# A change to a kernel

A Trainium2 kernel in Tile. Each change is traced through the code before it is run; then its result is given, and at the end why.

## The inputs

From the reference program:

~~~python
D_MODEL = 1024
BATCH = 1
SEQ = 512
DEPTH = 1
CHUNK = 64
EPS = 1e-6
A_HEADS = 8
A_DK = 128
A_DV = 256
CONV_W = 4
B_HEADS = 4
B_DK = 256
B_DV = 512
ROPE_BASE = 10000.0
D_FF = 4 * D_MODEL
A_QK = A_HEADS * A_DK
A_V = A_HEADS * A_DV
B_QK = B_HEADS * B_DK
B_V = B_HEADS * B_DV
IN_SIZES = (A_QK, A_QK, A_V, A_V, A_HEADS, A_HEADS, B_QK, B_QK, B_V, B_V, D_MODEL, D_MODEL)
D_IN = sum(IN_SIZES)
kernel_name = "hybrid_gdn_retention_sandwich_block"
_drawn_inputs = setup_inputs
def setup_inputs(seed: int = 0) -> dict:
    key = jax.random.key(seed)
    ks = jax.random.split(key, 16)
    L = DEPTH
    def nrm(k, shape, fan_in):
        return jax.random.normal(k, shape, jnp.float32) * fan_in ** -0.5
    def gain(k, shape):
        return 1.0 + 0.05 * jax.random.normal(k, shape, jnp.float32)
    x = jax.random.normal(ks[0], (BATCH, SEQ, D_MODEL), jnp.float32)
    dt = jnp.exp(jax.random.uniform(ks[8], (L, A_HEADS), jnp.float32,
                                    minval=math.log(1e-3), maxval=math.log(1e-1)))
    dt_bias = dt + jnp.log(-jnp.expm1(-dt))
    a_log = jnp.log(jax.random.uniform(ks[9], (L, A_HEADS), jnp.float32, minval=1.0, maxval=16.0))
    return {
        "x": x,
        "norm_mix_pre": gain(ks[1], (L, D_MODEL)),
        "norm_mix_post": gain(ks[2], (L, D_MODEL)),
        "norm_mlp_pre": gain(ks[3], (L, D_MODEL)),
        "norm_mlp_post": gain(ks[4], (L, D_MODEL)),
        "w_in": nrm(ks[5], (L, D_MODEL, D_IN), D_MODEL),
        "conv_a": nrm(ks[6], (L, CONV_W, 2 * A_QK + A_V), CONV_W),
        "a_log": a_log,
        "dt_bias": dt_bias,
        "norm_a": gain(ks[7], (L, A_DV)),
        "norm_b": gain(ks[10], (L, B_V)),
        "w_br_a": nrm(ks[11], (L, A_V, D_MODEL), A_V),
        "w_br_b": nrm(ks[12], (L, B_V, D_MODEL), B_V),
        "w_out": nrm(ks[13], (L, D_MODEL, D_MODEL), D_MODEL),
        "w_up": nrm(ks[14], (L, D_MODEL, D_FF), D_MODEL),
        "w_down": nrm(ks[15], (L, D_FF, D_MODEL), D_FF),
    }
def setup_inputs(seed=0):
    import zlib
    import numpy as np
    out = dict(_drawn_inputs(seed))
    spreads = {}
    factors = {}
    for name, (base, spread) in spreads.items():
        noise = np.random.default_rng([zlib.crc32(name.encode()), seed]).standard_normal(out[name].shape)
        drawn = base * np.exp(spread * noise) if base else spread * noise
        out[name] = __import__('jax').numpy.asarray(drawn.astype(out[name].dtype))
    for name, factor in factors.items():
        out[name] = (out[name] * factor).astype(out[name].dtype)
    return out
~~~

## The kernel

This version passes the check below. Parts that the changes do not touch are left out, as marked.

~~~python
import itertools
from contextlib import ExitStack
import numpy as np
import concourse.bass as bass
import concourse.tile as tile
from concourse import mybir
from concourse._compat import with_exitstack
F32 = mybir.dt.float32
F32R = mybir.dt.float32r
I32 = mybir.dt.int32
BF16 = mybir.dt.bfloat16
AF = mybir.ActivationFunctionType
ALU = mybir.AluOpType
PSUM = bass.MemoryType.PSUM
DRAM = bass.MemoryType.DRAM
P = 128
T = 512
D = 1024
# ... lines 19 to 22 left out
OFF_GA, OFF_GBR = 12304, 13328
# ... lines 24 to 26 left out
def shape_constants():
# ... lines 28 to 36 left out
    same = (s // 64) == (t // 64)
    past = (s // 64) < (t // 64)
    dist = np.where(same, np.abs(t - s), t - s).astype(np.float64)
    dec = []
# ... lines 41 to 43 left out
    decay = np.stack(dec).astype(np.float32)
# ... lines 45 to 50 left out
def hybrid_block_kernel(ctx: ExitStack, tc: tile.TileContext, a: dict, out: bass.AP):
    nc = tc.nc
    x_d = a["x"][0]
    w_in = a["w_in"][0]
    w_br = [a["w_br_a"][0], a["w_br_b"][0]]
    w_out, w_up, w_down = a["w_out"][0], a["w_up"][0], a["w_down"][0]
    cp = ctx.enter_context(tc.tile_pool(name="cp", bufs=1))
    ring = ctx.enter_context(tc.tile_pool(name="ring", bufs=3))
    raw_pools = [(ring, "raw")]
    loads = itertools.count()
    trickle = []
    later_copies = [24]
    ahead = [200]
    marks = []
    act = ctx.enter_context(tc.tile_pool(name="act", bufs=2))
    sm = ctx.enter_context(tc.tile_pool(name="sm", bufs=2))
    psm = ctx.enter_context(tc.tile_pool(name="psm", bufs=4, space=PSUM))
    psx = ctx.enter_context(tc.tile_pool(name="psx", bufs=4, space=PSUM))
    dr = ctx.enter_context(tc.tile_pool(name="dr", bufs=2, space=DRAM))
    def mm3(ps, lhs, rhs, first, last):
        lh, ll = lhs
        rh, rl = rhs
        nc.tensor.matmul(ps, lh, rh, start=first, stop=False)
        nc.tensor.matmul(ps, lh, rl, start=False, stop=False)
        nc.tensor.matmul(ps, ll, rh, start=False, stop=last)
    def weights(src, k0, nk, c0, ncols, keep=None, paced=True):
        n = nk * ncols
        i = next(loads)
        pool, tag = raw_pools[i % len(raw_pools)]
        raw = pool.tile([P, 1024], F32, tag=tag, name="raw", bufs=2)
        load = nc.sync.dma_start(
            raw[:, :n].rearrange("p (k c) -> p k c", k=nk),
            src[k0 * P : (k0 + nk) * P, c0 : c0 + ncols].rearrange("(k p) c -> p k c", p=P),
        )
        if paced and i >= 13 and len(trickle) > later_copies[0]:
            copy_block(load)
        with ExitStack() as behind:
            for mark in marks if i < 9 else ():
                behind.enter_context(tc.issue_after(mark.ins))
            return split_weights(raw, n, nk, keep, ahead[0] if i >= 6 else 0)
    def copy_block(load):
        sums, part, k = trickle.pop(0)
        with tc.issue_after(load.ins):
            sums.copy(part, k)
    def split_weights(raw, n, nk, keep=None, ahead=200):
        if keep is None:
            hi = ring.tile([P, 1024], F32R, tag="whi", name="whi")
# ... lines 98 to 107 left out
    class BlockSums:
        def __init__(self, src, c1, c2, tag):
            def block(kh, c):
                return src[4 * kh * P : 4 * (kh + 1) * P, c : c + 512].rearrange("(k p) c -> p k c", p=P)
            self.w12, self.first = block(0, c2), [block(0, c1), block(0, c1), block(1, c2), block(1, c1)]
            self.t = [dr.tile([P, 4, 512], F32, tag=f"{tag}{i}", name="sums", bufs=1) for i in range(4)]
            trickle.extend((self, i, k) for i in (2, 1, 3, 0) for k in (0, 2))
        def copy(self, i, k):
            nc.sync.dma_start(self.t[i][:, k : k + 2, :], self.first[i][:, k : k + 2, :])
        def adds(self):
            for i, k in ((2, 0), (1, 0), (3, 0), (2, 2), (1, 2), (3, 2), (0, 0), (0, 2)):
                src = (self.w12, self.t[2], self.w12, self.t[1])[i]
                yield self.t[i][:, k : k + 2, :], src[:, k : k + 2, :]
        def weights(self, i, ks):
            return block_weights(self.t[i - 1][:, 2 * ks : 2 * ks + 2, :])
    def block_weights(block):
        n = next(loads)
        pool, tag = raw_pools[n % len(raw_pools)]
# ... lines 126 to 142 stand in the diff
        nc.vector.tensor_tensor(a22, a21, a22, ALU.subtract)
# ... lines 144 to 150 stand in the diff
    def bank(pool):
        if pool is psx:
            return [psx.tile([P, T], F32, tag="dl", name="dl", bufs=3) for _ in range(2)]
        return [psm.tile([P, T], F32, tag="mm", name="mm") for _ in range(2)]
    def block_products(src, sums, product):
# ... lines 156 to 162 left out
    def seven(src, c1, c2, sums, product, temp, out):
# ... lines 164 to 208 left out
    def feature_major(src, xs, c0, ncols, kts, krow0=0):
        nf = ncols // P
        pss = [psm.tile([P, xs[0].shape[2]], F32, tag="mm", name="mm") for _ in range(nf)]
        step = 1024 // ncols
        for k0 in range(0, kts, step):
            wh, wl = weights(src, krow0 + k0, step, c0, ncols)
            for f in range(nf):
                fs = slice(f * P, (f + 1) * P)
                for kk in range(step):
                    kt = k0 + kk
                    mm3(
                        pss[f],
                        (wh[:, kk, fs], wl[:, kk, fs]),
                        (xs[0][:, kt, :], xs[1][:, kt, :]),
                        kt == 0,
                        kt == kts - 1,
                    )
        return pss
    def token_major(src, lhs, c0, kts, krow0=0):
        pss = [psm.tile([P, T], F32, tag="mm", name="mm") for _ in range(4)]
        for k0 in range(0, kts, 2):
            wh, wl = weights(src, krow0 + k0, 2, c0, 512)
            for t in range(4):
                tt = slice(t * P, (t + 1) * P)
                for kk in range(2):
                    kt = k0 + kk
                    mm3(
                        pss[t],
                        [x[:, tt] for x in lhs(kt)],
                        (wh[:, kk, :], wl[:, kk, :]),
                        kt == 0,
                        kt == kts - 1,
                    )
        return pss
# ... lines 243 to 250 left out
        for _ in range(3):
# ... lines 252 to 256 left out
        nc.scalar.activation(hi, ps, AF.Copy, scale=scale)
# ... lines 258 to 265 left out
    def transpose(ps, src):
        nc.tensor.transpose(ps, src, ident)
    xs = [act.tile([P, 8, T], F32R, tag="actT", name="actT") for _ in range(2)]
# ... lines 269 to 283 left out
    def rows_to_features(xn, t, dst):
        tt = slice(t * P, (t + 1) * P)
        for half in range(2):
            ps = psx.tile([P, 4, P], F32, tag="dl", name="tr", bufs=3)
            for kk in range(4):
                k = half * 4 + kk
                transpose(ps[:, kk, :], xn[:, k * P : (k + 1) * P])
# ... lines 291 to 305 stand in the diff
        nc.vector.memset(ones, 1.0)
        first = xp.tile([1, 1], F32, name="first", bufs=1)
# ... lines 308 to 311 left out
        pw = psm.tile([P, T], F32, tag="mm", name="warm")
# ... lines 313 to 315 left out
        k_acc = cp.tile([P, 4, D], F32R, tag="acc", name="keep")
        kept = [(k_acc[:, 2 * i, :], k_acc[:, 2 * i + 1, :]) for i in range(2)]
        for _ in range(2):
            w = act.tile([P, 2, D], F32R, tag="og", name="keep")
            kept.append((w[:, 0, :], w[:, 1, :]))
        xts, raws = [], []
        for pair in range(2):
# ... lines 323 to 337 left out
        pv = psx.tile([P, 4, P], F32, tag="dl", name="tr", bufs=3)
# ... lines 339 to 359 left out
            return [psx.tile([P, 2, 256], F32, tag="dl", name="tr", bufs=3) for _ in range(n)]
        def to_features(t, xn, pss, transpose=transpose, ks=range(8)):
            for k in ks:
                transpose(pss[k % 4][:, k // 4, t % 2 * P : t % 2 * P + P], xn[:, k * P : (k + 1) * P])
        def features(pair, k, pss, pin):
            tt = slice(256 * pair, 256 * pair + 256)
            ps, w = pss[k % 4][:, k // 4, :], wf[:, k : k + 1]
            pin(nc.scalar.activation(xs[0][:, k, tt], ps, AF.Copy, scale=w))
            pin(nc.vector.scalar_tensor_tensor(xs[1][:, k, tt], ps, w, xs[0][:, k, tt], ALU.mult, ALU.subtract))
# ... lines 369 to 384 left out
        pss = banks(3) + [psx.tile([P, 2, 256], F32, tag="tr", name="tr", bufs=1)]
# ... lines 386 to 393 left out
        first_keys = [psm.tile([P, T], F32, tag="mm", name="mm") for _ in range(4)]
# ... lines 395 to 424 left out
        pss = banks(3)
# ... lines 426 to 432 left out
        raw = ring.tile([P, 1024], F32, tag="raw", name="raw", bufs=2).rearrange("p (k c) -> p k c", k=8)
        nc.sync.dma_start(raw, w_in[:, OFF_BA : OFF_BA + P].rearrange("(k p) c -> p k c", p=P))
        next(loads)
        ba_w = ring.tile([P, 1024], F32R, tag="whi", name="whi").rearrange("p (k c) -> p k c", k=8)
# ... lines 437 to 459 left out
        pba = psx.tile([P, T], F32, tag="tr", name="pba", bufs=1)
        order = (0, 4, 1, 5, 2, 6, 3, 7)
# ... lines 462 to 472 left out
        pv = psx.tile([P, 4, P], F32, tag="dl", name="tr", bufs=3)
# ... lines 474 to 477 left out
    pa2 = delta_rule.enter_context(tc.tile_pool(name="pa2", bufs=1))
    class Clock:
        def __init__(self):
            self.now = self.vec = self.tr = 0.0
            self.events = {}
            self.chains = []
        def matmul(self, *args, **kwargs):
            m = tc.keep_in_program_order(nc.tensor.matmul(*args, **kwargs))
            n = args[2].free_size() if hasattr(args[2], "free_size") else int(np.prod(args[2].shape[1:]))
            if args[1].dtype == F32R:
                self.now += 0.0135 + n / 2400
            else:
                self.now += 0.006 + 4 * n / 2400
            return m
        def transpose(self, ps, src, by=None):
            tc.keep_in_program_order(nc.tensor.transpose(ps, src, ident if by is None else by))
            self.now += 0.109
        def vector(self, us, after=0.0):
            self.vec = max(self.vec, self.now + after) + us
            return self.vec - self.now
        def bank(self):
            while self.tr > self.now:
                yield self.tr - self.now
        def done(self, name, after=0.0):
            self.events[name] = self.now + after
        def start(self, chain, after=0.0):
            self.chains.append([self.now + after, chain])
        def ready(self, wait):
            if isinstance(wait, str):
# ... lines 507 to 542 left out
    clock = Clock()
    def product_features(src, xs, c0, ncols, kts, krow0, finish):
        nf = ncols // P
        pss = [psm.tile([P, T], F32, tag="mm", name="mm") for _ in range(nf)]
# ... lines 547 to 564 left out
    def product_tokens(src, c0, kts, finish):
        pss = [psm.tile([P, T], F32, tag="mm", name="mm") for _ in range(4)]
        for k0 in range(0, kts, 2):
            clock.vector(1.2)
            wh, wl = weights(src, k0, 2, c0, 512)
            for t in range(4):
                tt = slice(t * P, (t + 1) * P)
                for kk in range(2):
                    kt = k0 + kk
# ... lines 574 to 578 left out
                if k0 + 2 == kts:
                    finish(t, pss[t])
                yield
    def token_bank():
        return psx.tile([P, 4, P], F32, tag="tr", name="tr", bufs=1)
    def chain_bank():
        return psx.tile([P, 4, P], F32, tag="dl", name="dl", bufs=3)
    scratch = pa2.tile([P, T + 16], F32, tag="vn", name="scratch")
# ... lines 587 to 593 stand in the diff
            nc.scalar.copy(baT[:, i * 256 : i * 256 + 256], pba[0:32, i * 256 : i * 256 + 256])
        yield 1.5
        pb = chain_bank()
# ... lines 597 to 631 left out
        sums, totals = (pg[:, i, 0:32].rearrange("p (h c) -> p h c", c=4) for i in range(2))
# ... lines 633 to 658 left out
    def gated_features(o_t, norms, tb=None):
        og = [act.tile([P, 4, T], F32R, tag="og", name="og") for _ in range(2)]
        for f in range(4):
            ps = psx.tile([P, 4, P], F32, tag="tr", name="tr", bufs=1)
            for t in range(4):
                transpose(ps[:, t, :], o_t.feature(t, f))
            split_from(ps.rearrange("p t c -> p (t c)"), og[0][:, f, :], og[1][:, f, :], norms(f))
# ... lines 666 to 672 stand in the diff
        def __call__(self, t):
            return self.rows(t)
    def conv_silu(ps, ch, y, th=None):
        def tap(j):
            return convw[:, j * 32 + ch : j * 32 + ch + 1]
        with tc.high_priority(CONV_PRIO):
            nc.scalar.activation(y, ps, AF.Copy, scale=tap(3))
# ... lines 680 to 688 left out
    def to_tokens(src, bank=token_bank):
        pt = bank()
        for c in range(4):
            clock.transpose(pt[:, c, :], src[:, c * P : (c + 1) * P])
        return pt
    def sum_squares(pt, dst):
        for c in range(4):
# ... lines 696 to 718 stand in the diff
        mt = acc_tile = None
        ssks = [pa2.tile([P, 16], F32, name=f"ssk{g4}") for g4 in range(2)]
        def key_tile(h, ps, th=None):
            conv_silu(ps, 8 + h, kf[:, h, :], th)
            yield clock.vector(2.7, 0.9) + CONV_US + 0.6
            pt = to_tokens(kf[:, h, :], chain_bank)
            with tc.high_priority(KEY_PRIO):
# ... lines 726 to 728 left out
        def keys_chain(g4):
# ... lines 730 to 733 left out
            ns = slice(16 * g4, 16 * g4 + 16)
# ... lines 735 to 748 left out
                pk = psx.tile([P, 4, P], F32, tag="dl", name="dl", bufs=3)
# ... lines 750 to 761 left out
        def base_inverse():
            yield "mt0"
            mrb = act.tile([P, 2, 1024], F32, tag="og", name="mrb")
# ... lines 765 to 770 left out
            rn = act.tile([P, 32, 64], F32, tag="og", name="rn")
# ... lines 772 to 774 left out
            with tc.high_priority(INV_PRIO):
# ... lines 776 to 783 left out
                for j in range(31):
# ... lines 785 to 796 left out
                    for p in parts:
                        r = rb3[:, j + 1 + p.start : j + 1 + p.stop, 0:ni]
                        nc.vector.tensor_tensor(r, r, t3[:, p], ALU.subtract)
                nc.vector.transpose(rn[:, :, 0:32].rearrange("p n c -> p c n"), rb3.rearrange("p c i -> p i c"))
                nc.scalar.copy(rn[blocks[1], :, 32:64], rn[blocks[1], :, 0:32])
# ... lines 802 to 808 stand in the diff
            ys = [y.rearrange("p (n c) -> p n c", n=8) for h in (1, 0) for y in (rn_all[1][:, h, 0:512], rn_all[1][:, h, 512:1024])]
            pairs = [(slice(b, b + 32), slice(b + 32, b + 64)) for b in (0, 64)]
            def bank(w):
                ps = psx.tile([P, T], F32, tag="dl", name="dl", bufs=3)
                return ps[:, : 8 * w].rearrange("p (n c) -> p n c", n=8)
            for (m0, ns, rn), y in zip(groups, ys):
                p1 = bank(32)
# ... lines 816 to 852 left out
        vts, qfs, rqs, rows_of, ogs, zzs = {}, {}, {}, {}, {}, {}
# ... lines 854 to 872 left out
            qf = qfs[g2] = pa2.tile([P, 2, T], F32, tag="qf", name="qf", bufs=3)
# ... lines 874 to 883 left out
                pk = psx.tile([P, 4, P], F32, tag="dl", name="dl", bufs=3)
# ... lines 885 to 898 left out
                def finish(f, ps):
                    clock.start(value_chain(g2, f, ps))
# ... lines 901 to 908 left out
                def finish(f, ps):
                    pss[f] = ps
                    if f == 1:
                        clock.start(query_chain(g2, pss))
# ... lines 913 to 917 left out
                def finish(t, ps):
                    with tc.issue_after(exps[-1].ins):
                        nc.scalar.activation(zz[:, t, :], ps, AF.Silu)
# ... lines 921 to 998 left out
        def gate_chain(g2):
            yield f"z{g2}"
            if g2:
                yield f"ya{g2 - 1}"
            vt, zz, rstd = vts[g2], zzs[g2], rows_of[g2]
            for hh in range(2):
                for t in range(4):
                    ap = vt[:, 2 * hh : 2 * hh + 2, t, :]
                    nc.vector.scalar_tensor_tensor(
# ... lines 1008 to 1015 stand in the diff
            for f in range(4):
                yield from clock.bank()
# ... lines 1018 to 1020 left out
                clock.tr = clock.now + TR_US
                hi, lo = og[0][:, f, :], og[1][:, f, :]
                scale = na[:, f % 2 : f % 2 + 1]
                nc.scalar.activation(hi, ps.rearrange("p t c -> p (t c)"), AF.Copy, scale=scale)
                ya_marks.append(
                    nc.vector.scalar_tensor_tensor(
                        lo, ps.rearrange("p t c -> p (t c)"), scale, hi, ALU.mult, ALU.subtract
                    )
# ... lines 1029 to 1034 stand in the diff
            for g2 in range(4):
                for f in range(4):
                    yield f"v{g2}{f}"
# ... lines 1038 to 1043 stand in the diff
                for j in (1, 3):
                    second_half(f, (j,))
# ... lines 1046 to 1048 left out
        def second_keys_filler():
            ths = act.tile([P, 4, T], F32, tag="og", name="th")
            def finish(f, ps):
                clock.start(key_tile(4 + f, ps, ths[:, f, :]))
            for half in range(2):
                yield from product_features(
                    w_in, xs, OFF_KA + 512 + half * 256, 256, 8, 0, lambda f, ps: finish(2 * half + f, ps)
# ... lines 1056 to 1058 left out
        for step in first_keys_filler():
            while any(clock.ready(c[0]) <= clock.now for c in clock.chains):
# ... lines 1061 to 1066 stand in the diff
        clock.start(delta_chain())
        clock.run(
# ... lines 1069 to 1087 left out
        prev = ogs[3]
        ahead[0] = 200
    with tc.tile_pool(name="pb", bufs=1) as pb_:
        rope = pb_.tile([P, 2, T], F32, name="rope")
# ... lines 1092 to 1105 stand in the diff
                    row = 2 * th + t
                    if ch:
                        nc.vector.tensor_tensor(g[:, row, :], ps[t], u[t], op)
                        out2(row)
                    elif u is None:
                        out1(row, ps[t])
                    else:
                        nc.vector.tensor_tensor(u[t], ps[t], u[t], op)
                        out1(row, u[t])
            seven(w_in, c1, c2, sums, token_product(quarters), tmp, out)
        def rotary(pss, dst):
# ... lines 1117 to 1122 left out
            nc.vector.tensor_tensor(r[0], r[0], r[1], ALU.subtract)
            nc.vector.tensor_tensor(r[2], r[2], r[3], ALU.add)
            for i in range(2):
                nc.scalar.copy(dst[0][:, i, :], r[2 * i])
                nc.vector.tensor_tensor(dst[1][:, i, :], r[2 * i], dst[0][:, i, :], ALU.subtract)
# ... lines 1128 to 1135 stand in the diff
            qs, ks = [qs[:, 0], qs[:, 1]], [ks[:, 0], ks[:, 1]]
            rotary(pss, qs)
            rotary(feature_major(w_in, xs, OFF_KB + h * 256, 256, 8), ks)
            if h == 0:
                ya_marks.append(ya_partial(3, prev))
# ... lines 1141 to 1144 left out
                ps = psx.tile([P, T], F32, tag="dl", name="dl", bufs=3)
# ... lines 1146 to 1161 left out
        def features(h, rows):
            return gated_features(rows, lambda f: nb[:, 4 * h + f : 4 * h + f + 1])
        def outputs(h, scs):
            vs = [pb_.tile([P, 4, T], F32R, tag=f"vr{i}", name="vr") for i in range(2)]
            gs = pb_.tile([P, 4, T], F32, tag="kr", name="gs")
# ... lines 1167 to 1172 left out
            o = pb_.tile([P, 4, T], F32, tag="qr", name="o")
            ss = pb_.tile([P, 4], F32, tag="oss", name="oss")
            for j in range(4):
                ps = psx.tile([P, T], F32, tag="dl", name="dl", bufs=3)
# ... lines 1177 to 1186 left out
                nc.scalar.activation(tmp("osq"), ps, AF.Square, accum_out=ss[:, j : j + 1])
            v = pb_.tile([P, 4], F32, tag="ov", name="ov")
            nc.vector.tensor_scalar(v, ss, 1.0 / 512, EPS, ALU.mult, ALU.add)
            rstd = rsqrt(v, 4, "b")
            for t in range(4):
                nc.vector.scalar_tensor_tensor(
# ... lines 1193 to 1255 stand in the diff
            w = pm.tile([P, D], F32, tag=tag, name=tag)
            rows_in.append(nc.gpsimd.dma_start(w, vec.partition_broadcast(P)))
            return w
        wpost = broadcast_row(a["norm_mix_post"][0], "post")
# ... lines 1260 to 1268 stand in the diff
                    hs = slice(half * 512, half * 512 + 512)
                    mm3(pss[i][half], lhs(kt, tiles[i]), (wh[:, 0, hs], wl[:, 0, hs]), kt == 0, kt == 7)
                if len(tiles) == 2:
                    for kt in range(8):
                        if kt == 6 and len(raw_pools) == 1:
                            raw_pools.append((pm, "raw"))
                        kept[kt] = weights(src, krow0 + kt, 1, 0, D, keeps(kt))
# ... lines 1276 to 1310 left out
            return [halves(act.tile([P, 4, T], F32R, tag="og", name="keep")) for _ in range(2)]
        def four_keeps(pool, tag):
            w = pool.tile([P, 4, D], F32R, tag=tag, name="keep")
# ... lines 1314 to 1316 left out
        def mix_done(t, ps):
            xn = add_normed(t, ps, wpost)
            y = norm_halves([(x2[:, t, hs], lambda half: None) for hs in hss])
            for half in range(2):
                hs = hss[half]
                nc.vector.scalar_tensor_tensor(xn[:, hs], x2[:, t, hs], y, wmlp[:, hs], ALU.mult, ALU.mult)
            rows_to_features(xn, t, hn)
        keeps = [None] * 3 + og_keeps() + s4_keep() + four_keeps(pm, "r4")
        row_tiles(
            w_out,
            lambda kt, t: [m[:, kt, t * P : (t + 1) * P] for m in mix],
# ... lines 1328 to 1333 stand in the diff
                nc.vector.tensor_tensor(r, ps, u, op)
                ps = r
            nc.scalar.activation(r, ps, AF.Relu)
            nc.scalar.activation(r, r, AF.Square)
            return split(r, dst) if dst else None
        def split(r, dst):
# ... lines 1340 to 1346 stand in the diff
                og = [act.tile([P, 2, 4, 256], F32R, tag="og", name="ffq") for _ in range(2)]
                a2 = act.tile([P, 2, 2, 4, 256], F32R, tag="actT", name="ffq")
                self.a2 = a2
                self.dst = {
                    "11": [og[0][:, 0], og[0][:, 1]],
                    "12": [a2[:, 0, 0], a2[:, 1, 0]],
                    "22": [a2[:, 0, 1], a2[:, 1, 1]],
                }
                self.last = grp == 3
                if self.last:
                    self.dst["21"] = [og[1][:, 0], og[1][:, 1]]
                else:
                    s23 = act.tile([P, 2, 2, 4, 256], F32R, tag="actT", name="ffq")
                    s4 = pm.tile([P, 2, 4, 256], F32R, tag="s4", name="ffq")
                    for i, s in enumerate((og[1], s23[:, 0], s23[:, 1], s4)):
                        self.dst[f"s{i + 1}"] = [s[:, 0], s[:, 1]]
            def fs(self, name, f):
                return [w[:, f : f + 2, :] for w in self.dst[name]]
            def take(self, kh, f, ps, th=None):
# ... lines 1366 to 1372 left out
                else:
                    square_relu(ps.rearrange("p (h t) -> p h t", h=2), r, None)
                    for th in range(2):
                        name = f"{th + 1}1"
                        if name in self.dst:
                            split(r[:, th], [w[:, f, :] for w in self.dst[name]])
            def first_sums(self, f):
                fs = slice(f, f + 2)
                r11, r21, r22 = self.r[:, 0, 0, fs, :], self.r[:, 0, 1, fs, :], self.r[:, 1, 1, fs, :]
                nc.vector.tensor_tensor(r22, r21, r22, ALU.subtract)
                nc.vector.tensor_tensor(r21, r11, r21, ALU.subtract)
                nc.vector.tensor_tensor(r11, r22, r11, ALU.subtract)
                split(r11, self.fs("s2", f))
            def other_sums(self):
                split(self.r[:, 1, 1], self.dst["s1"])
                split(self.r[:, 0, 1], self.dst["s3"])
                nc.vector.tensor_tensor(self.r[:, 1, 0], self.r[:, 1, 0], self.r[:, 0, 0], ALU.add)
                split(self.r[:, 1, 0], self.dst["s4"])
        def seven_down(grp, x):
            src = w_down[grp * D : (grp + 1) * D, :]
            plain, summed = block_products(src, down_sums[grp], token_product(x))
            p1, u2 = ([pm.tile([P, T], F32, tag="u", name=n, bufs=4) for _ in range(2)] for n in ("p1", "u2"))
            def add(th, ch, parts, op=ALU.add, new=False):
                with tc.high_priority(400 if new else 0):
                    for t in range(2):
                        dst = facc[:, 2 * th + t, hss[ch]]
# ... lines 1399 to 1424 left out
            add(1, 1, p1, ALU.subtract)
# ... lines 1426 to 1428 left out
            add(0, 1, u2, ALU.subtract)
        facc = pm.tile([P, 4, D], F32, tag="facc", name="facc")
# ... lines 1431 to 1437 stand in the diff
                        with tc.high_priority(150 * half):
                            sq.take(half, f, pss[f], th)
                            if half and f % 2 and not sq.last:
                                sq.first_sums(f - 1)
            if not sq.last:
                sq.other_sums()
            if grp < 3:
                seven_down(grp, sq.dst)
            else:
                wk = four_keeps(act, "actT") + s4_keep()
                for i in range(2):
                    h = pm.tile([P, 8, T], F32R, tag=f"hn{i}", name="keep").rearrange("p k t -> p (k t)")
                    wk += [(h[:, j * 1024 : j * 1024 + 1024], h[:, j * 1024 + 1024 : j * 1024 + 2048]) for j in (0, 2)]
                wk += four_keeps(pm, "r4")[:1]
                def ff_tile(kt, t):
                    tt = slice((t % 2) * P, (t % 2 + 1) * P)
                    return [w[:, kt % 4, tt] for w in sq.dst[f"{t // 2 + 1}{kt // 4 + 1}"]]
                def ff_done(t, ps):
                    parts = [facc[:, t, hs] for hs in hss]
                    for half in range(2):
                        nc.vector.tensor_tensor(parts[half], parts[half], ps[half], ALU.add)
                    add_normed(t, parts, wpost)
# ... lines 1460 to 1466 stand in the diff
]
def kernel(**inputs):
    import concourse.bacc as _bacc
    from concourse.bass_utils import run_bass_kernel_spmd as _run
# ... lines 1471 to 1484 left out
~~~

## The check

Each version is built for the chip and then run in the instruction-level simulator with its race detector on. The run must end, and the outputs must be finite and agree with the reference within bounds. A version can fail by a data race, a semaphore race, a deadlock, NaN or inf, wrong values, a read of memory that it has not written, or a refusal by the build. The simulator fills memory that was never written with NaN and refuses most reads of bytes that still belong to an earlier tile. Tile gives a tile its slot at its first write; tiles of one tag take their slots in the order in which the code first writes them, while other ready work may be reordered; a deadlock over slots is found when the kernel is built.

## Change 1, to the kernel above

~~~diff
--- before.py
+++ after.py
@@ -126,17 +126,19 @@
         raw = pool.tile([P, 1024], F32, tag=tag, name="raw", bufs=2)
         nc.sync.dma_start(raw.rearrange("p (k c) -> p k c", k=2), block)
         return split_weights(raw, 1024, 2)
+    ga_sums = BlockSums(w_in, OFF_GA, OFF_GA + 512, "ga")
     vg_sums = [BlockSums(w_in, OFF_VB + h * 512, OFF_GB + h * 512, f"vg{h}") for h in range(4)]
+    gb_sums = BlockSums(w_in, OFF_GBR, OFF_GBR + 512, "gb")
     down_sums = [BlockSums(w_down[grp * D : (grp + 1) * D, :], 0, 512, f"dn{grp}") for grp in range(3)]
-    adds = itertools.chain.from_iterable(sums.adds() for sums in vg_sums + down_sums)
+    adds = itertools.chain.from_iterable(sums.adds() for sums in [ga_sums] + vg_sums + [gb_sums] + down_sums)
     def add_blocks(mark, n):
         with tc.issue_after(mark.ins):
             for dst, src in itertools.islice(adds, n):
                 tc.keep_in_program_order(nc.gpsimd.dma_start(dst, src, accum_op=ALU.add))
     def quarter(xs, kh, th):
         return [x[:, 4 * kh : 4 * kh + 4, 256 * th : 256 * th + 256] for x in xs]
-    def sum_quarters(xs, full, sums, quarters):
-        a11, a12, a21, a22 = full
+    def sum_quarters(xs, full, form, quarters):
+        (a22, a11), a21, a12 = full
         for a, (kh, th) in ((a21, (0, 1)), (a22, (1, 1)), (a11, (0, 0)), (a12, (1, 0))):
             h, l = quarter(xs, kh, th)
             nc.vector.tensor_tensor(a, h, l, ALU.add)
@@ -144,7 +146,8 @@
         nc.vector.tensor_tensor(a21, a11, a21, ALU.subtract)
         nc.vector.tensor_tensor(a11, a22, a11, ALU.subtract)
         nc.vector.tensor_tensor(a12, a12, a11, ALU.add)
-        for i, (a, s) in enumerate(zip((a22, a11, a21, a12), sums)):
+        for i, a in enumerate((a22, a11, a21, a12)):
+            s = form(i)
             nc.scalar.copy(s[:, 0], a)
             nc.vector.tensor_tensor(s[:, 1], a, s[:, 0], ALU.subtract)
             quarters[f"s{i + 1}"] = [s[:, 0], s[:, 1]]
@@ -291,15 +294,32 @@
             ks = slice(half * 4, half * 4 + 4)
             nc.scalar.copy(dst[0][:, ks, tt], ps)
             nc.vector.tensor_tensor(dst[1][:, ks, tt], ps, dst[0][:, ks, tt], ALU.subtract)
+    forms = ExitStack()
+    pf = forms.enter_context(tc.tile_pool(name="pf", bufs=1))
+    class Halves:
+        def __init__(self, n, tiles):
+            self.n, self.tiles = n, tiles
+        def __getitem__(self, key):
+            p, n, *rest = key
+            i = (n.start if isinstance(n, slice) else n) // self.n
+            o = i * self.n
+            n = slice(n.start - o, n.stop - o) if isinstance(n, slice) else n - o
+            return self.tiles[i][(p, n, *rest)]
+    def two_halves(pool, name, tag, n, width):
+        return Halves(n, [
+            pf.tile([P, n, width], F32, tag=tag, name=name),
+            pool.tile([P, n, width], F32, name=name),
+        ])
     delta_rule = ExitStack()
     pa = delta_rule.enter_context(tc.tile_pool(name="pa", bufs=1))
-    kf = pa.tile([P, 8, T], F32, name="kf")
-    kd = pa.tile([P, 32, P], F32, name="kd")
-    rt = pa.tile([P, 32, P], F32, name="rt")
+    kf = two_halves(pa, "kf", "f0", 4, T)
+    kd = two_halves(pa, "kd", "f1", 16, P)
+    rt = two_halves(pa, "rt", "f2", 16, P)
     rinv = pa.tile([P, 32], F32, name="rinv")
     br = pa.tile([P, 32], F32, name="br")
     brd = pa.tile([P, 32], F32, name="brd")
-    nc.gpsimd.memset(rt, 0.0)
+    for i in range(2):
+        nc.gpsimd.memset(rt.tiles[i], 0.0)
     with tc.tile_pool(name="xp", bufs=2) as xp:
         warm = xp.tile([P, T], BF16, name="warm", bufs=1)
         nc.vector.memset(warm, 0.0)
@@ -587,7 +607,7 @@
     g_d = dr.tile([32, P], F32, tag="g", name="g_d", bufs=1)
     exps = []
     pool_marks = []
-    dall = pa2.tile([P, 32, P], F32, name="dall")
+    dall = two_halves(pa2, "dall", "f3", 16, P)
     def small_chain():
         baT = pa2.tile([32, T], F32, tag="st", name="baT")
         for i in range(2):
@@ -666,7 +686,7 @@
         return og
     def branch_partial(w, og, krow0):
         for half in range(2):
-            yield half, feature_major(w, og, half * 512, 512, 4, krow0)
+            yield half, token_major(w, lambda kt: [o[:, kt, :] for o in og], half * 512, 4, krow0)
     class Rows:
         def __init__(self, rows, feature):
             self.rows, self.feature = rows, feature
@@ -696,23 +716,58 @@
             junk = sm.tile([P, 480], BF16, tag="junk", name="junk", bufs=1)[:, :P]
             nc.scalar.activation(junk, pt[:, c, :], AF.Square, accum_out=dst[:, c : c + 1])
     ya_marks = []
+    quarters = {"11": quarter(xs, 0, 0), "12": quarter(xs, 1, 0), "22": quarter(xs, 1, 1)}
+    def acc_rows(t, half):
+        return acc_t[:, t, half * 512 : half * 512 + 512]
     def ya_partial(g2, og):
-        for half, pss in branch_partial(w_br[0], og, 4 * g2):
-            for f in range(4):
-                dst = acc[:, half * 4 + f, :]
-                with tc.high_priority(300):
-                    added = nc.vector.tensor_tensor(dst, dst, pss[f], ALU.add)
+        for half in range(2):
+            ws = []
+            for pair in range(2):
+                pss = bank((psx, psm)[pair])
+                for j in range(2):
+                    if not pair:
+                        ws.append(weights(w_br[0], 4 * g2 + 2 * j, 2, half * 512, 512))
+                    wh, wl = ws[j]
+                    for i in range(2):
+                        tt = slice((2 * pair + i) * P, (2 * pair + i + 1) * P)
+                        for kk in range(2):
+                            kt = 2 * j + kk
+                            mm3(
+                                pss[i], [o[:, kt, tt] for o in og], (wh[:, kk, :], wl[:, kk, :]), kt == 0, kt == 3
+                            )
+                for i in range(2):
+                    dst = acc_rows(2 * pair + i, half)
+                    with tc.high_priority(300):
+                        added = nc.vector.tensor_tensor(dst, dst, pss[i], ALU.add)
         return added
     def ya_filler(g2):
         def make():
-            for quarter in range(4):
-                def finish(f, ps, quarter=quarter):
-                    dst = acc[:, quarter * 2 + f, :]
-                    if g2 == 0:
-                        nc.scalar.copy(dst, ps)
-                    else:
-                        nc.vector.tensor_tensor(dst, dst, ps, ALU.add)
-                yield from product_features(w_br[0], ogs[g2], quarter * 256, 256, 4, 4 * g2, finish)
+            og = ogs[g2]
+            for half in range(2):
+                ws = []
+                for pair in range(2):
+                    pss = [psm.tile([P, T], F32, tag="mm", name="mm") for _ in range(2)]
+                    for j in range(2):
+                        if not pair:
+                            clock.vector(1.2)
+                            ws.append(weights(w_br[0], 4 * g2 + 2 * j, 2, half * 512, 512))
+                        for i in range(2):
+                            t = 2 * pair + i
+                            tt = slice(t * P, (t + 1) * P)
+                            for kk in range(2):
+                                kt = 2 * j + kk
+                                for q in range(3):
+                                    clock.matmul(
+                                        pss[i], og[q // 2][:, kt, tt], ws[j][q % 2][:, kk, :],
+                                        start=kt + q == 0, stop=kt == 3 and q == 2,
+                                    )
+                            if j:
+                                dst = acc_rows(t, half)
+                                if g2 == 0:
+                                    nc.scalar.copy(dst, pss[i])
+                                else:
+                                    nc.vector.tensor_tensor(dst, dst, pss[i], ALU.add)
+                            yield
             clock.done(f"ya{g2}")
         return make
     with delta_rule:
@@ -802,7 +857,9 @@
                 wide = mb.rearrange("p (n c) -> p n c", c=32)
                 nc.vector.transpose(wide.rearrange("p n c -> p c n"), rb3)
                 for b in (1, 3, 0, 2):
-                    nc.scalar.copy(rt[blocks[b], :, blocks[b]], wide[blocks[b]])
+                    for i in range(2):
+                        ns = slice(16 * i, 16 * i + 16)
+                        nc.scalar.copy(rt[blocks[b], ns, blocks[b]], wide[blocks[b], ns])
             clock.done("inverse", INV_US)
         def double_blocks():
             groups = [(m0, slice(m0, m0 + 8), rn_all[0][:, m0 : m0 + 8, :]) for m0 in (0, 8, 16, 24)]
@@ -1008,8 +1065,8 @@
                         ap, ap, rstd[:, hh * 4 + t : hh * 4 + t + 1], zz[:, t, hh * 256 : hh * 256 + 256].rearrange("p (a n) -> p a n", a=2),
                         ALU.mult, ALU.mult,
                     )
-            if g2 in (1, 2):
-                add_blocks(ya_marks[-1], 8 + 2 * g2)
+            if g2:
+                add_blocks(ya_marks[-1], 16)
             clock.done(f"gate{g2}")
             yield GATE_US
             og = ogs[g2] = [act.tile([P, 4, T], F32R, tag="og", name="og") for _ in range(2)]
@@ -1029,6 +1086,14 @@
                 )
                 yield FEAT_US
             clock.done(f"og{g2}")
+        def feature_sums():
+            x = pf.tile([P, 2, 4, 256], F32, tag="f3", name="full")
+            y = pf.tile([P, 2, 4, 256], F32, tag="f2", name="full")
+            z = pa2.tile([P, 2, T], F32, tag="qf", name="full", bufs=3)
+            def form(i):
+                return pf.tile([P, 2, 4, 256], F32R, tag=f"f{(0, 1, 3, 2)[i]}", name="xsum")
+            full = (x[:, 0], x[:, 1]), z.rearrange("p a (k t) -> p (a k) t", k=2), y[:, 0]
+            sum_quarters(xs, full, form, quarters)
         def delta_chain():
             yield "inverse"
             yield from double_blocks()
@@ -1038,6 +1103,8 @@
                 yield f"q{g2}"
                 yield from recurrence(g2)
                 clock.start(gate_chain(g2))
+                if g2 == 1:
+                    feature_sums()
         def first_keys_filler():
             ths = pa2.tile([P, 4, T], F32, tag="zz", name="th")
             for f in range(4):
@@ -1061,6 +1128,7 @@
                 clock.step(next(c for c in clock.chains if clock.ready(c[0]) <= clock.now))
         acc = cp.tile([P, 8, T], F32, tag="acc", name="acc")
         mt = acc.rearrange("p k t -> p (k t)").rearrange("p (n c) -> p n c", c=P)
+        acc_t = acc.rearrange("p k t -> p (k t)").rearrange("p (t d) -> p t d", t=4)
         clock.start(keys_chain(0))
         clock.start(keys_chain(1))
         clock.start(base_inverse())
@@ -1092,14 +1160,9 @@
         nc.gpsimd.dma_start(rope, a["c_rope"])
         cos, sin = rope[:, 0, :], rope[:, 1, :]
         accb = acc
-        ya_d = dr.tile([P, 8, T], F32, tag="ya", name="ya_d", bufs=1)
+        ya_d = dr.tile([P, 4, D], F32, tag="ya", name="ya_d", bufs=1)
         def tmp(name):
             return pb_.tile([P, T], F32, tag="tm", name=name, bufs=8)
-        quarters = {"11": quarter(xs, 0, 0), "12": quarter(xs, 1, 0), "22": quarter(xs, 1, 1)}
-        def feature_sums():
-            full = [pb_.tile([P, 2, 4, 256], F32, tag=f"vr{i}", name="full") for i in range(2)]
-            sums = [pb_.tile([P, 2, 4, 256], F32R, tag=f"xs{i}", name="xsum") for i in range(4)]
-            sum_quarters(xs, [f[:, i] for f in full for i in range(2)], sums, quarters)
         def values_and_gates(sums, c1, c2, g, out1, out2):
             def out(th, ch, ps, u=None, op=None):
                 for t in range(2):
@@ -1128,8 +1191,8 @@
         def scores(h, rows):
             dec = pb_.tile([P, T], F32, tag="dec", name="dec")
             decay = nc.gpsimd.dma_start(dec, a["c_decay"][h])
-            if h:
-                add_blocks(decay, (8, 2, 4)[h - 1])
+            if h > 1:
+                add_blocks(decay, 8)
             pss = feature_major(w_in, xs, OFF_QB + h * 256, 256, 8)
             og = features(h - 1, rows) if rows else None
             qs, ks = (pb_.tile([P, 2, 2, T], F32R, tag=nm, name=nm) for nm in ("qr", "kr"))
@@ -1193,63 +1256,85 @@
                     o[:, t, :], o[:, t, :], rstd[:, t : t + 1], gs[:, t, :], ALU.mult, ALU.mult
                 )
             return Rows(None, lambda t, f: o[:, t, f * P : (f + 1) * P])
-        def gate_product(off, half):
-            return feature_major(w_in, xs, off + half * 512, 512, 8)
+        def gate_unit(sums, off, gated):
+            def out(th, ch, ps, u=None, op=None):
+                for t in range(2):
+                    src = ps[t]
+                    if u is not None:
+                        with tc.high_priority(400):
+                            nc.vector.tensor_tensor(u[t], ps[t], u[t], op)
+                        src = u[t]
+                    gated(2 * th + t, ch, src)
+            seven(w_in, off, off + 512, sums, token_product(quarters), tmp, out)
         rows = None
         for h in range(4):
             scs, og = scores(h, rows)
             if h == 0:
-                with tc.issue_after(ya_marks[-1].ins):
-                    feature_sums()
-                for half in range(2):
-                    pss = gate_product(OFF_GA, half)
-                    for f in range(4):
-                        ta = tmp("g_t")
-                        nc.scalar.activation(ta, pss[f], AF.Tanh, scale=0.5)
-                        dst = acc[:, half * 4 + f, :]
-                        nc.vector.scalar_tensor_tensor(dst, ta, 1.0, dst, ALU.add, ALU.mult)
-                    nc.gpsimd.dma_start(ya_d[:, half * 4 : half * 4 + 4, :], acc[:, half * 4 : half * 4 + 4, :])
+                def gate_a(t, half, src):
+                    ta = tmp("g_t")
+                    nc.scalar.activation(ta, src, AF.Tanh, scale=0.5)
+                    dst = acc_rows(t, half)
+                    nc.vector.scalar_tensor_tensor(dst, ta, 1.0, dst, ALU.add, ALU.mult)
+                gate_unit(ga_sums, OFF_GA, gate_a)
+                for t in range(4):
+                    nc.gpsimd.dma_start(ya_d[:, t, :], acc_t[:, t, :])
             else:
                 for half, pss in branch_partial(w_br[1], og, 4 * (h - 1)):
-                    for f in range(4):
-                        dst = accb[:, half * 4 + f, :]
+                    for t in range(4):
+                        dst = acc_rows(t, half)
                         if h == 1:
-                            nc.scalar.copy(dst, pss[f])
+                            nc.scalar.copy(dst, pss[t])
                         else:
-                            nc.vector.tensor_tensor(dst, dst, pss[f], ALU.add)
+                            nc.vector.tensor_tensor(dst, dst, pss[t], ALU.add)
             if h == 0:
                 raw_pools.append((pb_, "ych"))
                 later_copies[0] = 0
             rows = outputs(h, scs)
-        gates = []
-        ya = []
-        for half in range(2):
-            ya.append(pb_.tile([P, 4, T], F32, tag=f"xs{2 + half}", name="ya"))
-            kept = nc.gpsimd.dma_start(ya[half], ya_d[:, half * 4 : half * 4 + 4, :])
-        add_blocks(kept, 10)
-        for half in range(2):
-            pss = gate_product(OFF_GBR, half)
-            if half == 0:
-                og = features(3, rows)
-            tbt = pb_.tile([P, 4, T], F32, tag=f"xs{half}", name="tb")
-            for f in range(4):
-                nc.scalar.activation(tbt[:, f, :], pss[f], AF.Tanh, scale=0.5)
-            gates.append(tbt)
-            for f in range(4):
-                ft = half * 4 + f
-                m = accb[:, ft, :]
-                nc.vector.scalar_tensor_tensor(m, tbt[:, f, :], 1.0, m, ALU.add, ALU.mult)
-                nc.vector.tensor_tensor(m, m, ya[half][:, f, :], ALU.add)
+        og = features(3, rows)
+        ya, gates = [], []
+        for i in range(2):
+            ya.append(pb_.tile([P, 2, D], F32, tag=f"vr{i}", name="ya"))
+            kept = nc.gpsimd.dma_start(ya[i], ya_d[:, 2 * i : 2 * i + 2, :])
+            gates.append(pb_.tile([P, 2, D], F32, tag=("qr", "kr")[i], name="tb"))
+        add_blocks(kept, 0)
+        def gate_b(t, half, src):
+            hs = slice(half * 512, half * 512 + 512)
+            tb = gates[t // 2][:, t % 2, hs]
+            nc.scalar.activation(tb, src, AF.Tanh, scale=0.5)
+            m = acc_rows(t, half)
+            nc.vector.scalar_tensor_tensor(m, tb, 1.0, m, ALU.add, ALU.mult)
+            nc.vector.tensor_tensor(m, m, ya[t // 2][:, t % 2, hs], ALU.add)
+        gate_unit(gb_sums, OFF_GBR, gate_b)
+        kept = []
+        for i in (1, 0, 3, 2):
+            keep = None
+            if i != 2:
+                w = pf.tile([P, 2, D], F32R, tag=f"f{i}", name="keep")
+                keep = w[:, 0, :], w[:, 1, :]
+            kept.append(weights(w_br[1], 12 + len(kept), 1, 0, D, keep))
         mix = [act.tile([P, 8, T], F32R, tag="actT", name="actT") for _ in range(2)]
-        for half, pss in branch_partial(w_br[1], og, 12):
-            for f in range(4):
-                ft = half * 4 + f
-                m = gates[half][:, f, :]
-                nc.vector.scalar_tensor_tensor(m, m, 1.0, pss[f], ALU.add, ALU.mult)
-                nc.vector.tensor_tensor(m, m, accb[:, ft, :], ALU.add)
-                nc.scalar.activation(mix[0][:, ft, :], m, AF.Copy, scale=0.5)
-                nc.vector.scalar_tensor_tensor(mix[1][:, ft, :], m, 0.5, mix[0][:, ft, :], ALU.mult, ALU.subtract)
+        for pair in (1, 0):
+            pss = [[psm.tile([P, T], F32, tag="mm", name="mm") for _ in range(2)] for _ in range(2)]
+            for i in range(2):
+                t = 2 * pair + i
+                tt = slice(t * P, (t + 1) * P)
+                for half in range(2):
+                    hs = slice(half * 512, half * 512 + 512)
+                    for kt in range(4):
+                        mm3(
+                            pss[i][half], [o[:, kt, tt] for o in og], [w[:, 0, hs] for w in kept[kt]], kt == 0, kt == 3
+                        )
+                    m = gates[pair][:, i, hs]
+                    nc.vector.scalar_tensor_tensor(m, m, 1.0, pss[i][half], ALU.add, ALU.mult)
+                    nc.vector.tensor_tensor(m, m, acc_rows(t, half), ALU.add)
+                    ps = psx.tile([P, 4, P], F32, tag="dl", name="tr", bufs=3)
+                    for f in range(4):
+                        transpose(ps[:, f, :], m[:, f * P : (f + 1) * P])
+                    fs = slice(half * 4, half * 4 + 4)
+                    nc.scalar.activation(mix[0][:, fs, tt], ps, AF.Copy, scale=0.5)
+                    nc.vector.scalar_tensor_tensor(mix[1][:, fs, tt], ps, 0.5, mix[0][:, fs, tt], ALU.mult, ALU.subtract)
         raw_pools.pop()
+    forms.close()
     with tc.tile_pool(name="pm", bufs=1) as pm:
         rows_in = []
         def broadcast_row(vec, tag):
@@ -1260,9 +1345,9 @@
         wmlp = broadcast_row(a["norm_mlp_pre"][0], "wmlp")
         x2 = acc.rearrange("p k t -> p (k t)").rearrange("p (t d) -> p t d", t=4)
         hn = [pm.tile([P, 8, T], F32R, tag=f"hn{i}", name="hn") for i in range(2)]
-        def row_tiles(src, lhs, krow0, keeps, done):
+        def row_tiles(src, lhs, krow0, keeps, done, order):
             kept = {}
-            for tiles in ((0, 1), (2,), (3,)):
+            for tiles in order:
                 pss = [[psm.tile([P, T], F32, tag="mm", name="mm") for _ in range(2)] for _ in tiles]
                 def product(i, half, kt):
                     wh, wl = kept[kt]
@@ -1328,6 +1413,7 @@
             0,
             lambda kt: keeps[kt],
             mix_done,
+            ((2, 3), (0,), (1,)),
         )
         def square_relu(ps, r, dst, u=None, op=None):
             if u is not None:
@@ -1340,7 +1426,7 @@
             return nc.scalar.copy(dst[0], r), nc.vector.tensor_tensor(dst[1], r, dst[0], ALU.subtract)
         wpost = broadcast_row(a["norm_mlp_post"][0], "post")
         with tc.issue_after(rows_in[1].ins):
-            add_blocks(residual, 10)
+            add_blocks(residual, 8)
         class Squares:
             def __init__(self, grp):
                 self.r = pm.tile([P, 2, 2, 4, 256], F32, tag="r4", name="r4")
@@ -1431,7 +1517,7 @@
         for grp in range(4):
             sq = Squares(grp)
             for half in range(2):
-                for th in (None,) if grp or half else (0, 1):
+                for th in (None,) if grp or half else (1, 0):
                     tt = slice(0, T) if th is None else slice(256 * th, 256 * th + 256)
                     pss = feature_major(w_up, [h[:, :, tt] for h in hn], grp * 1024 + half * 512, 512, 8)
                     for f in range(4):
@@ -1460,7 +1546,7 @@
                     for half in range(2):
                         eng = nc.scalar if half else nc.sync
                         eng.dma_start(out[0, t * P : (t + 1) * P, hss[half]], x2[:, t, hss[half]])
-                row_tiles(w_down, ff_tile, grp * 8, lambda kt: wk[kt], ff_done)
+                row_tiles(w_down, ff_tile, grp * 8, lambda kt: wk[kt], ff_done, ((0, 1), (2,), (3,)))
 _INS = [
     "x", "norm_mix_pre", "norm_mix_post", "norm_mlp_pre", "norm_mlp_post", "w_in", "conv_a", "a_log",
     "dt_bias", "norm_a", "norm_b", "w_br_a", "w_br_b", "w_out", "w_up", "w_down",
~~~

### Trace

1. Hunks in order.
- `ga_sums` and `gb_sums` are added, and the `adds` chain becomes ga, vg0-3, gb, dn0-2.
- `sum_quarters` takes a `form` callback and a regrouped `full`.
- Pool `pf` (bufs=1, tags f0 to f3) opens; `kf`, `kd`, `rt` and `dall` become `Halves`, with the first half in `pf`.
- `branch_partial`, `ya_partial` and `ya_filler` go token-major into `acc_t`.
- The `rt` copies are split in two.
- `add_blocks` counts change: 16 for g2 of 1 to 3, 8 for h of 2 and 3, 0, then 8.
- `feature_sums` moves into the delta phase, after g2 == 1, on tags f3, f2 and `qf`.
- `ya_d`, the gates and the final branch product change to token rows, with transposes into `mix`.
- `row_tiles` takes an `order`; the first `w_up` group takes th as (1, 0).

2. Do the add counts match the blocks? There are nine `BlockSums`, each yielding 8 adds, so 72. The calls issue 16+16+16 in `gate_chain`, 8+8 in `scores`, 0, and 8 at the residual: 72. They group as ga+vg0, vg1+vg2, vg3+gb, dn0, dn1, dn2. Each group is a whole number of blocks.

3. Is every accumulated block copied first? The trickle holds 72 copies, and while `later_copies` is 24 it releases 48, which are the six blocks ga, vg and gb. By the visible shapes, loads before the gates are about 4 first-key loads, 1 ba, 4 second-key loads, 10 per g2 (values 4, queries 2, z 4) and 4 per ya filler. At gate 1 that gives at least 33 loads, hence at least 20 copies from i = 13, and 16 are needed. At gate 2 it gives 47 loads and 34 copies, and 32 are needed. At gate 3 it gives 61 and 48, and 48 are needed. The value and query loops are partly left out, so the exact fit is not fully provable, but it shows no shortfall.

4. `Halves` arithmetic. For `rt`, n = 16: the copy loop passes `slice(0, 16)` and `slice(16, 32)`. For the second, i = 1 and o = 16, giving `slice(0, 16)` in tile 1. For `kf`, n = 4: `kf[:, 8 // 2, :]` maps to tile 1, index 0. Each half is 8192 bytes per partition: 4\*512\*4, or 16\*128\*4. Some uses of these four names are in left-out lines, and nothing is assumed about them. Both `rt` halves still get `memset(..., 0.0)`.

5. Token-major ya. `acc_t` views `acc` as (t d), 4 by 1024, the same bytes as 8 by 512. `ya_filler(0)` covers t = 0..3 for both halves with `nc.scalar.copy` before later g2 add. In `ya_filler`, `q` of 0, 1, 2 gives hi·hi, hi·lo, lo·hi, with start only at kt+q == 0 and stop at kt == 3, q == 2. Each bank has one group. That is consistent.

6. `feature_sums`, unpacked. `x` is [P, 2, 4, 256] F32 under tag f3, and `y` has the same shape under f2. `z` is a `qf` tile viewed as [P, 4, 256]. The call passes `full = (x[:, 0], x[:, 1]), z..., y[:, 0]`, and the callee does `(a22, a11), a21, a12 = full`. So a22 and a11 are in f3, a21 is in the qf slot, and a12 is `y[:, 0]` in f2.

7. Are the earlier f2 and f3 tenants dead? `y` is first written by the a12 add, which needs `rt.tiles[0]` (chunks 0..15) released. `feature_sums` is traced after `recurrence` for g2 == 1, and 16 blocks are the first half of 32. The indexing of the recurrence is left out, so only plausibility is available here.

8. The output loop is `for i, a in enumerate((a22, a11, a21, a12))` with `s = form(i)`, and `form` gives tags f(0, 1, 3, 2)[i], each with one slot.
- i = 0: s in f0, reads a22 in f3. The old tenant of f0 is `kf`'s first half. No overlap.
- i = 1: s in f1, reads a11 in f3. No overlap.
- i = 2: s in f3, reads a21 in the qf slot. The f3 tenant is `x`; its last accessors are the copy and subtract of i = 0 and 1 and the earlier arithmetic, all before. The slot frees.
- i = 3: s in f2, reads a12, which is `y[:, 0]`, itself the tenant of f2.

9. Can i = 3 ever start? The first write of s is `nc.scalar.copy(s[:, 0], a)`. It must obtain the only f2 slot, held by `y`. `y` is released only after all of its accessors, and these include this same copy, which reads `a`, and then `nc.vector.tensor_tensor(s[:, 1], a, s[:, 0], ALU.subtract)`. So the copy waits for a release that waits for the copy.

10. Does any detail break that circle? `pf` is opened with `bufs=1`, and no `pf.tile` call in `feature_sums` overrides it. The tag expression for i = 3 is f2 and `y` has `tag="f2"`. s is a new tile rather than an alias of `y`, so the copy is not an in-place write. Reordering other ready work does not help, because one instruction is both the last holder's reader and the new tile's first writer. The cycle closes on every schedule. Had a21 been in `y` and a12 in `z`, the tag order (0, 1, 3, 2) would have worked: i = 2 would read f2 into f3, and i = 3 would read qf into f2. The two operands therefore stand in the wrong slots for that tag order.

11. Remaining places, briefly. `gate_a` multiplies `acc_rows` after `ya_partial(3)` has added. The `ya` tiles take vr0 and vr1, and the gates take qr and kr, after `features(3, rows)` has read `o` in qr. In the final product, `kept` uses f1, f0 and f3 plus two ring tiles (hi and lo), after `gate_unit` has read the sums in those tags. Per pair, `pss` holds four mm banks out of four. `row_tiles` runs tiles (2, 3) first, matching pair 1 first. The activation reading [P, 4, P] from PSUM writes `mix[0][:, fs, tt]` of equal shape, and F32R is a 4-byte dtype in SBUF. The left-out lines leave `gate_unit`'s inner PSUM use unseen.

12. Weighing. The certain fault is the f2 cycle in `feature_sums`, independent of timing and found when slots are allocated at the build, before any simulation. The tight copy count of step 3 is only a possibility and would be met later. The forecast is a deadlock over slots.

Verdict before the run: it deadlocks (chance of passing: 4 in 100).

### Result

The version deadlocked.

~~~text
DeadlockException: Deadlock detected!
Tile xsum_2845 (needed by I-2846, InstTensorCopy from kernel.py::151) is waiting for a slot of tag 'f2' of pool 'pf' (bufs=1); all of that tag's slots are held by full_2826.
Tile dec_6129 (needed by I-6130, InstDMACopy from kernel.py::1193) is waiting for a slot of tag 'dec' (without tag= or offset=, a tile's tag is its name) of pool 'pb' (bufs=1); all of that tag's slots are held by dec_5388.
Tile raw_5212 (needed by I-5213, InstDMACopy from kernel.py::127) is waiting for a slot of tag 'raw' (without tag= or offset=, a tile's tag is its name) of pool 'ring' (bufs=2); all of that tag's slots are held by raw_5134, raw_5176.
Tile whi_5136 (needed by I-5138, InstTensorCopy from kernel.py::102) is waiting for a slot of tag 'whi' (without tag= or offset=, a tile's tag is its name) of pool 'ring' (bufs=3); all of that tag's slots are held by whi_4983, whi_5001, whi_5118.
Tile raw_5238 (needed by I-5239, InstDMACopy from kernel.py::127) is waiting for a slot of tag 'ych' of pool 'pb' (bufs=2); all of that tag's slots are held by raw_5158, raw_5194.
If the tiles on a line above must be live at the same time, raise bufs= for their tag or give some of them another tag.
  line 1567, in kernel: with tile.TileContext(nc) as tc:
~~~

## Trying a fix

Steps 9 and 10 found this fault: `xsum_2845`, needed by I-2846 at line 151, is the `s` of i = 3 and waits for `f2`, held by `full_2826`, which is `y`. A repair can keep the copy's source out of `f2`; step 10 names the exchange.

~~~diff
--- before.py
+++ after.py
@@ -1093,5 +1093,5 @@
             def form(i):
                 return pf.tile([P, 2, 4, 256], F32R, tag=f"f{(0, 1, 3, 2)[i]}", name="xsum")
-            full = (x[:, 0], x[:, 1]), z.rearrange("p a (k t) -> p (a k) t", k=2), y[:, 0]
+            full = (x[:, 0], x[:, 1]), y[:, 0], z.rearrange("p a (k t) -> p (a k) t", k=2)
             sum_quarters(xs, full, form, quarters)
         def delta_chain():
~~~

The i = 2 pass now reads a21 from `y` into `f3`, whose `x` is finished, so `f2` frees before i = 3 reads a12 from `z`. Shapes, tags and space totals stay the same. `z` is held one pass longer in its `qf` slot, and `y` is now written by the first add, which should be harmless. The other waits in the message look like consequences. The copy count of step 3 and the new gate code remain unproven risks. Chance of passing: 86 in 100.

The patched version gave wrong values.

~~~text
output 0 (1, 512, 1024): relative error 2.216e-01 (under 2e-2 is asked for); farthest at (0, 470, 269): -4.179071426391602 for -1.343313455581665
~~~

### A second try, on top of the first

The deadlock of the first try is gone, and a second fault that it hid now shows. The error, 2.216e-01, is farthest at token 470, a row of th = 1. The printed unit `values_and_gates` treats `u` in two ways: for ch = 1 it writes `g[:, row, :]` and leaves `u[t]` whole, and only for ch = 0 does it overwrite `u[t]`. The change's `gate_unit` runs `nc.vector.tensor_tensor(u[t], ps[t], u[t], op)` for both. The left-out body of `seven` likely hands one partial sum to (1, 1) and then to (1, 0), so the second output is built on a finished one, in both gates. Tile keeps the order, so only the values go wrong. A repair can give ch = 1 its own destination; doing so in `gate_unit` mends both gates without touching `seven`.

~~~diff
--- before.py
+++ after.py
@@ -1262,7 +1262,7 @@
                     src = ps[t]
                     if u is not None:
+                        src = tmp("g_u") if ch else u[t]
                         with tc.high_priority(400):
-                            nc.vector.tensor_tensor(u[t], ps[t], u[t], op)
-                        src = u[t]
+                            nc.vector.tensor_tensor(src, ps[t], u[t], op)
                     gated(2 * th + t, ch, src)
             seven(w_in, off, off + 512, sums, token_product(quarters), tmp, out)
@@ -1272,5 +1272,5 @@
             if h == 0:
                 def gate_a(t, half, src):
-                    ta = tmp("g_t")
+                    ta = src if half else tmp("g_t")
                     nc.scalar.activation(ta, src, AF.Tanh, scale=0.5)
                     dst = acc_rows(t, half)
~~~

With `u[t]` kept whole for ch = 1, both gates follow the contract that the passing unit shows, and ch = 0 stays as it was. `gate_a` reuses the new tile for its tanh, so its count of `tm` tiles does not grow; `gate_b` takes one more short-lived tile per row out of eight slots, which likely fits. The open risks are that `seven` shares its sums in another way, or that another wrong value remains in left-out lines. Chance of passing: 82 in 100.

The patched version passed the check.

The run confirms that the version with both patches passes; it was not run on a chip. The patch cures the deadlock and the wrong values, gives up no part of the change and adds no order between engines by hand. That `seven` reads a sum again after ch = 1 was a guess at left-out lines, which the pass supports without showing them. Reusing `src` for the tanh in `gate_a` was not tested alone.

## Why change 1 failed

Two rules decide the case. A tile gets its slot at its first write, and its release depends on all its accessors; so where a tag has one slot, a new tile cannot first be written from the tag's present tenant. This is the stated behaviour of Tile, and the build confirmed it. Before the change the sources stood in tags vr0 and vr1 and the results in xs0 to xs3, so no result took a source's slot.

The second rule: a partial sum that feeds several outputs may be overwritten only at its last use. Tile orders the accesses as the code writes them, so it keeps a value overwritten too early just as faithfully. The rule follows from the arithmetic; `values_and_gates` obeys it, and the passing run bears it out, while the order of uses in `seven` is likely only. Before the change the gate products came from `feature_major` and had no shared sums.

On a chip. The build stops while the instructions are being ordered, so no program exists and nothing reaches a chip.

The trace in hindsight. The forecast of a deadlock was right, and steps 9 and 10 decided it; the exchange named in step 10 removed it.

The trace did not find the second fault. Step 11 named `gate_unit` for the tags of the sums it reads and for its unseen PSUM use, but did not follow what it does to `u`, though the different treatment of `u` for ch = 1 stood in the printed `values_and_gates`.

Recounted: 9 × 8 = 72 adds, 16+16+16+8+8+0+8 = 72, and 4·512·4 = 16·128·4 = 8192 bytes.

Steps 3, 4 and 7 rested partly on left-out lines: load counts, uses of the split tiles, and the recurrence's indexing. The patched version passed with all of these unchanged, which shows no fault there under the check but does not recount them.

To carry over. Where a loop makes each result in a bufs=1 tag that a source tile also holds, list for every trip the tag read and the tag written: a trip that first writes a new tile by reading the tag's present tenant cannot get its slot. Where a new callback takes over the role of an old one, compare which of its arguments each overwrites.
